# A change to a kernel

A Trainium2 kernel in Tile. Each change is traced through the code before it is run; then its result is given, and at the end why.

## The inputs

From the reference program:

~~~python
D_MODEL = 4096
BATCH = 1
SEQ = 256
DEPTH = 1
H_A = 16
QK_NOPE = 128
QK_ROPE = 64
QK_DIM_A = QK_NOPE + QK_ROPE
V_DIM_A = 128
Q_LORA = 1024
KV_LORA = 512
ROPE_THETA = 10000.0
H_B = 16
HEAD_DIM_B = 128
IDX_HEADS = 32
IDX_DIM = 64
TOPK_MAX = 256
N_BUCKETS = 32
MAX_DISTANCE = 128
Q_BLOCK = 128
EPS = 1e-6
WIDTH_A = H_A * V_DIM_A
WIDTH_B = H_B * HEAD_DIM_B
COL_SIZES = [
    Q_LORA,
    KV_LORA,
    QK_ROPE,
    H_B * HEAD_DIM_B,
    HEAD_DIM_B,
    HEAD_DIM_B,
    IDX_HEADS * IDX_DIM,
    IDX_DIM,
    IDX_HEADS,
    WIDTH_A,
    WIDTH_B,
    D_MODEL,
    D_MODEL,
]
IN_COLS = int(sum(COL_SIZES))
SPLIT_POINTS = [int(v) for v in np.cumsum(COL_SIZES)[:-1]]
kernel_name = "hybrid_mla_dsa_gated_merge"
_drawn_inputs = setup_inputs
def setup_inputs(seed: int = 0) -> dict:
    key = jax.random.key(seed)
    ks = jax.random.split(key, 20)
    f32 = jnp.float32
    nrm = lambda k, shape, fan: jax.random.normal(k, shape, f32) * (fan ** -0.5)
    gain = lambda k, n: 1.0 + 0.05 * jax.random.normal(k, (n,), f32)
    x = jax.random.normal(ks[0], (BATCH, SEQ, D_MODEL), f32)
    offset = jax.random.randint(ks[1], (BATCH, 1), 0, 1024, dtype=jnp.int32)
    positions = offset + jnp.arange(SEQ, dtype=jnp.int32)[None, :]
    return {
        "x": x,
        "positions": positions,
        "g_pre": gain(ks[2], D_MODEL),
        "w_in": nrm(ks[3], (D_MODEL, IN_COLS), D_MODEL),
        "g_q_lat": gain(ks[4], Q_LORA),
        "g_kv_lat": gain(ks[5], KV_LORA),
        "w_uq": nrm(ks[6], (Q_LORA, H_A * QK_DIM_A), Q_LORA),
        "w_ukv": nrm(ks[7], (KV_LORA, H_A * (QK_NOPE + V_DIM_A)), KV_LORA),
        "g_qn_a": gain(ks[8], QK_DIM_A),
        "g_kn_a": gain(ks[9], QK_DIM_A),
        "g_qn_b": gain(ks[10], HEAD_DIM_B),
        "g_kn_b": gain(ks[11], HEAD_DIM_B),
        "t5_bias": 0.5 * jax.random.normal(ks[12], (N_BUCKETS, H_B), f32),
        "p_a": nrm(ks[13], (WIDTH_A, D_MODEL), WIDTH_A),
        "p_b": nrm(ks[14], (WIDTH_B, D_MODEL), WIDTH_B),
        "w_o": nrm(ks[15], (D_MODEL, D_MODEL), D_MODEL),
    }
def setup_inputs(seed=0):
    import zlib
    import numpy as np
    out = dict(_drawn_inputs(seed))
    spreads = {}
    factors = {'g_pre': 3.266,
     'g_q_lat': 8.0,
     'g_kv_lat': 8.0,
     'g_qn_a': 8.0,
     'g_kn_a': 8.0,
     'g_qn_b': 8.0,
     'g_kn_b': 8.0,
     't5_bias': 3.109}
    for name, (base, spread) in spreads.items():
        noise = np.random.default_rng([zlib.crc32(name.encode()), seed]).standard_normal(out[name].shape)
        drawn = base * np.exp(spread * noise) if base else spread * noise
        out[name] = __import__('jax').numpy.asarray(drawn.astype(out[name].dtype))
    for name, factor in factors.items():
        out[name] = (out[name] * factor).astype(out[name].dtype)
    return out
~~~

## The kernel

This version passes the check below. Parts that the changes do not touch are left out, as marked.

~~~python
from collections import deque
from contextlib import ExitStack
import concourse.bass as bass
import concourse.tile as tile
from concourse import mybir
from concourse._compat import with_exitstack
from concourse.masks import make_identity
F32 = mybir.dt.float32
F32R = mybir.dt.float32r
BF16 = mybir.dt.bfloat16
I32 = mybir.dt.int32
AF = mybir.ActivationFunctionType
ALU = mybir.AluOpType
AX = mybir.AxisListType
PSUM = bass.MemoryType.PSUM
P = 128
S = 256
D = 4096
KT = D // P
# ... lines 20 to 29 left out
C_GA, C_GB, C_MA, C_MB = 6048, 8096, 10144, 14240
@with_exitstack
def kernel_body(ctx: ExitStack, tc: tile.TileContext, x, positions, g_pre, w_in, g_q_lat,
                               g_kv_lat, w_uq, w_ukv, g_qn_a, g_kn_a, g_qn_b, g_kn_b, t5_bias, p_a, p_b,
                               w_o, cst, out):
    nc = tc.nc
    xf = x[0]
    of = out[0]
    cp = ctx.enter_context(tc.tile_pool(name="consts", bufs=1))
    ident = cp.tile([P, P], F32, name="ident")
    r = cp.tile([P, 2], F32, name="r")
    cp.tile([P, (-(nc.sbuf_base + 2 * 32 + P * 4) % 512) // 4], F32, name="fill")
    big = ctx.enter_context(tc.tile_pool(name="big", bufs=1))
    rp = ctx.enter_context(tc.tile_pool(name="fill2", bufs=1, side="right"))
    rp.tile([P, 120], F32, name="fill2")
    st_stack = ExitStack()
    st = st_stack.enter_context(tc.tile_pool(name="stream", bufs=1, side="right"))
    wk_stack = ExitStack()
    cq = wk_stack.enter_context(tc.tile_pool(name="consts2", bufs=1))
    ps_acc = ctx.enter_context(tc.tile_pool(name="ps_acc", bufs=2, space=PSUM))
    ps_tr = ctx.enter_context(tc.tile_pool(name="ps_tr", bufs=2, space=PSUM))
    ps_at = ctx.enter_context(tc.tile_pool(name="ps_at", bufs=2, space=PSUM))
# ... lines 52 to 58 stand in the diff
            self.eng, self.fixed, self.rate, self.credit = eng, fixed, rate, 0.0
        def __getattr__(self, name):
            fn = getattr(self.eng, name)
            def call(*args, **kw):
                out = args[0] if args else kw["out"]
                size = out
                if name in ("tensor_reduce",):
                    size = args[1] if len(args) > 1 else kw["in_"]
                n = 1
                for v in size.shape[1:]:
                    n *= v
                self.credit -= self.fixed + n * self.rate
                return fn(*args, **kw)
            return call
    dve = Meter(nc.vector, 0.07, 1.0 / 960)
    act = Meter(nc.scalar, 0.2, 1.0 / 1400)
    def copy_scaled(dst, src, scale=None):
        if scale is None:
            act.copy(dst, src)
        else:
            act.activation(dst, src, AF.Copy, scale=scale)
    def split(hi, lo, src, g=None):
        copy_scaled(hi, src, g)
        if g is None:
            dve.tensor_tensor(lo, src, hi.bitcast(F32), op=ALU.subtract)
        else:
            dve.scalar_tensor_tensor(lo, src, g, hi.bitcast(F32), op0=ALU.mult, op1=ALU.subtract)
# ... lines 86 to 89 left out
    def split_stacked(t, src):
        for e in range(2):
            own, other = slice(64 * e, 64 * e + 64), slice(64 - 64 * e, 128 - 64 * e)
            act.copy(t[e][own], src[own])
            dve.tensor_tensor(t[e][other], src[own], t[e][own].bitcast(F32), op=ALU.subtract)
    def flat(t):
        return t.rearrange("p a t -> p (a t)")
# ... lines 97 to 108 left out
    def acquire(what):
        while held.get(what, 0) >= LIMIT[what]:
            yield
        held[what] = held.get(what, 0) + 1
# ... lines 113 to 115 left out
    def spawn(gen, ready=None, lane="prep", space=1):
        pending.append((gen, ready, lane, space))
    def step(g):
        try:
            next(g)
# ... lines 121 to 123 left out
    def tick(share=(1.4, 1.6)):
        clock["t"] += 1
        for p in list(pending) if not clock["stalled"] else ():
            gen, ready, lane, space = p
            if clock["t"] >= lanes.get(lane, 0) and (ready is None or ready()):
                pending.remove(p)
                active.append(gen)
# ... lines 131 to 134 left out
        for g in list(active):
# ... lines 136 to 138 left out
            if not step(g):
                active.remove(g)
    def idle():
        while len(active) > 1 or pending:
            yield
    def drain():
        while active or pending:
# ... lines 146 to 148 left out
    def stream(stat, w, segs, done, pre=None, each=None, now=True):
        spec = (stat, w, segs, done, pre, each)
# ... lines 151 to 154 left out
    LOOK_SPLIT, LOOK_LO, LOOK_DMA = 2, 2, 6
    def run_streams():
        units = plan
        raws, his, los = {}, {}, {}
        n = len(units)
        def dma(i):
            if i >= n or i in raws:
                return
            (_, w, segs, *_), u = units[i]
            raw = raws[i] = st.tile([P, 2, 512], F32, name="raw", bufs=4)
            for k0, k1 in ((0, 1), (1, 2)) if i == 0 else ((0, 2),):
                o = 0
                for c0, wd in segs:
                    nc.sync.dma_start(
                        raw[:, k0:k1, o:o + wd],
                        w[(u * 2 + k0) * P:(u * 2 + k1) * P, c0:c0 + wd].rearrange("(k p) c -> p k c", p=P))
# ... lines 171 to 173 left out
        def width(i):
            return sum(s[1] for s in units[i][0][2])
        def k_parts(i):
            return (slice(0, 1), slice(1, 2)) if i < 2 else (slice(0, 2),)
        def hi_part(i):
            if i >= n or i in his:
                return
            t = his[i] = st.tile([P, 2, 512], F32R, name="hi", bufs=LOOK_SPLIT + 1)
            for ks in k_parts(i):
                nc.scalar.copy(t[:, ks, :width(i)], raws[i][:, ks, :width(i)])
        def lo_part(i):
# ... lines 185 to 187 left out
            t = los[i] = st.tile([P, 2, 512], F32R, name="lo", bufs=LOOK_LO + 1)
            for ks in k_parts(i):
                nc.vector.tensor_tensor(t[:, ks, :wd], raws[i][:, ks, :wd], his[i][:, ks, :wd].bitcast(F32),
                                        op=ALU.subtract)
            raws[i] = None
# ... lines 193 to 199 left out
        h0 = his[0] = st.tile([P, 2, 512], F32R, name="hi", bufs=LOOK_SPLIT + 1)
        l0 = los[0] = st.tile([P, 2, 512], F32R, name="lo", bufs=LOOK_LO + 1)
        def load_g():
# ... lines 203 to 206 left out
            nc.vector.tensor_copy(h0[:, 0, :], raws[0][:, 0, :])
        x_half(0, load_g)
        nc.scalar.copy(h0[:, 1, :], raws[0][:, 1, :])
        for kk in range(2):
            nc.vector.tensor_tensor(l0[:, kk, :], raws[0][:, kk, :], h0[:, kk, :].bitcast(F32), op=ALU.subtract)
# ... lines 212 to 219 left out
        for i, (spec, u) in enumerate(units):
            stat, w, segs, done, pre, each = spec
            if u == 0:
                if pre is not None:
                    pre()
                while held["acc"] >= 2:
# ... lines 226 to 228 left out
                accs[id(spec)] = [acc[:, 0], acc[:, 1]], acc
            accm, acc = accs[id(spec)]
# ... lines 231 to 239 left out
            for kk in range(2):
                k = 2 * u + kk
                xh, xl = stat[1](k)
                if i == 0:
                    for m in range(2):
                        ms = slice(m * P, (m + 1) * P)
                        nc.tensor.matmul(accm[m][:, :wd], xh[:, ms], his[0][:, kk, :wd], start=k == 0, stop=False)
                        nc.tensor.matmul(accm[m][:, :wd], xl[:, ms], his[0][:, kk, :wd], start=False, stop=False)
# ... lines 248 to 251 left out
                    for m in range(2):
                        ms = slice(m * P, (m + 1) * P)
                        nc.tensor.matmul(accm[m][:, :wd], xh[:, ms], los[0][:, kk, :wd], start=False, stop=False)
                else:
                    for m in range(2):
                        ms = slice(m * P, (m + 1) * P)
                        mm3(accm[m][:, :wd], xh[:, ms], xl[:, ms], his[i][:, kk, :wd], los[i][:, kk, :wd],
                            k == 0, k == nk - 1)
                if kk == 0:
                    if each is not None:
# ... lines 262 to 264 left out
            if k == nk - 1:
                active.insert(0, done(acc))
    zeros = cq.tile([P, 512], BF16, name="zeros")
    nc.vector.memset(zeros, 0.0)
    busy_bank = ps_at.tile([P, 2, S], F32, name="at")
    def keep_busy(n):
        for _ in range(n):
            nc.tensor.matmul(flat(busy_bank), zeros[:, :P], zeros, start=True, stop=True)
# ... lines 273 to 280 left out
    def rsqrt_mean(dst, ssum, n, n_el):
        dve.tensor_scalar(dst, ssum, 1.0 / n, EPS, op0=ALU.mult, op1=ALU.add)
        nc.gpsimd.tensor_tensor(dst, dst, nhalf[:, :n_el], op=ALU.pow)
# ... lines 284 to 295 left out
    wk = wk_stack.enter_context(tc.tile_pool(name="work", bufs=1))
    b_stack = ExitStack()
    bp = b_stack.enter_context(tc.tile_pool(name="bpool", bufs=1))
# ... lines 299 to 306 left out
    def split_blocks(hi, lo, k0, tr, g0, between=None):
        if between is not None:
            between()
        for a in range(2):
            copy_scaled(hi[:, k0 + a, :], tr[:, a * S:(a + 1) * S], gcol(g0 + a))
        for a in range(2):
            dve.scalar_tensor_tensor(lo[:, k0 + a, :], tr[:, a * S:(a + 1) * S], gcol(g0 + a),
                                     hi[:, k0 + a, :].bitcast(F32), op0=ALU.mult, op1=ALU.subtract)
    xth, xtl = [], []
    for c in range(8):
        xth.append(big.tile([P, 4, S], F32R, name=f"h{c}"))
        xtl.append(big.tile([P, 4, S], F32R, name=f"l{c}"))
    stat_x = (KT, lambda k: (xth[k // 4][:, k % 4, :], xtl[k // 4][:, k % 4, :]))
    xnat = {}
    def x_dma(c, part=None):
# ... lines 322 to 325 left out
        b0, b1 = (0, 512) if part is None else (256 * part, 256 * part + 256)
# ... lines 327 to 357 left out
    def x_dma_consts():
        g2 = wk.tile([P, 2, S], F32, name="s", bufs=2)[:16, 0, :P]
        nc.gpsimd.dma_start(cst_sb, cst)
        nc.gpsimd.dma_start(g2[0:8, :], g_q_lat.rearrange("(k p) -> k p", p=P))
        nc.gpsimd.dma_start(g2[8:12, :], g_kv_lat.rearrange("(k p) -> k p", p=P))
        for i, g in ((12, g_qn_b), (13, g_kn_b), (14, g_qn_a), (15, g_kn_a)):
            nc.gpsimd.dma_start(g2[i:i + 1, :], g[None, 0:P])
# ... lines 365 to 369 left out
        for s4 in range(4):
# ... lines 371 to 374 left out
        def later():
# ... lines 376 to 445 left out
    def rope(dst, src, tab):
        tmp = wk.tile([P, 2, 2, 64], F32, name="ropetmp")
        if len(src.shape) == 3:
            tmp = tmp[:, :, 0, :]
            lo, hi = (slice(None), slice(None), slice(0, 32)), (slice(None), slice(None), slice(32, 64))
        else:
            lo = (slice(None), slice(None), slice(None), slice(0, 32))
            hi = (slice(None), slice(None), slice(None), slice(32, 64))
# ... lines 454 to 456 left out
        dve.tensor_tensor(dst, dst, tmp, op=ALU.add)
    def prep_rope():
        ang = bp.tile([P, 2, 32], F32, name="ang")
        t1 = bp.tile([P, 2, 32], F32, name="rt1")
        t2 = bp.tile([P, 2, 32], F32, name="rt2")
        sn = bp.tile([P, 2, 32], F32, name="sn")
        cs = bp.tile([P, 2, 32], F32, name="cs")
# ... lines 464 to 473 left out
        act.activation(t2, ang, AF.Sin, bias=zero1, scale=0.5)
        act.activation(cs, t1, AF.Sin, bias=zero1)
        yield
        dve.scalar_tensor_tensor(sn, t2, 2.0, cs, op0=ALU.mult, op1=ALU.mult)
        dve.scalar_tensor_tensor(t1, t2, -2.0, t2, op0=ALU.mult, op1=ALU.mult)
        dve.tensor_scalar(cs, t1, 1.0, None, op0=ALU.add)
        for m in range(2):
            for gi, tab, reps in ((0, rope_q, 2), (1, rope_k, 1)):
                g1, g2 = grot[:, gi, 0:32], grot[:, gi, 32:64]
# ... lines 483 to 492 left out
    def t5():
# ... lines 494 to 514 left out
        for g4 in range(16):
# ... lines 516 to 525 left out
            for m in range(2):
                dst = bias[:, m].rearrange("p h (b g) -> p b h g", b=4)
# ... lines 528 to 533 left out
    def evac(acc, width, scale):
        dst = yield from get_nat()
# ... lines 536 to 552 left out
        lg = ps_at.tile([P, 2, S], F32, name="at")
# ... lines 554 to 567 left out
    def done_qi(j):
        def done(acc):
# ... lines 570 to 585 left out
    def topk():
        yield
        for _ in range(TOPK // 8):
# ... lines 589 to 593 left out
        dve.tensor_scalar(score, score, -2.0e38, NEG, op0=ALU.is_gt, op1=ALU.mult)
        dve.tensor_tensor(score, score, cm, op=ALU.add)
        for h4 in range(4):
            for m in range(2):
                yield
                dst = bias[:, m, h4 * 4:(h4 + 1) * 4, :]
                dve.tensor_tensor(dst, dst, score[:, m, None, :].to_broadcast([P, 4, S]), op=ALU.add)
            state["masked"] = h4
    def softmax_pv(s, nmx, sign, vh, vl, o_dst):
# ... lines 603 to 608 left out
        for m in range(2):
            dve.tensor_scalar(s[:, m, :], s[:, m, :], sm[:, m:m + 1], None, op0=ALU.mult)
# ... lines 611 to 615 left out
        split(flat(ph), flat(pl), transpose4(lambda sc, m: s[:, m, sc * P:(sc + 1) * P]))
# ... lines 617 to 619 left out
        pv = ps_at.tile([P, 2, S], F32, name="at")
        for sc in range(2):
            mm3(pv[:, 0, :], vh[:, sc, :], vl[:, sc, :], ph[:, sc, :], pl[:, sc, :], sc == 0, sc == 1)
        release("pth")
        act.copy(o_dst, pv[:, 0, :])
# ... lines 625 to 630 left out
    def b_prep(qn, cell, j):
# ... lines 632 to 635 left out
        dve.tensor_reduce(rq, sq.rearrange("p m (h d) -> p m h d", d=P), axis=AX.X, op=ALU.add)
# ... lines 637 to 640 left out
        for hp in range(2):
            yield from acquire("qth")
            qh, ql = q_pair_tiles()
            split(flat(qh), flat(ql), transpose4(lambda a, m: qn[:, m, (hp * 2 + a) * P:(hp * 2 + a + 1) * P]),
                  gcol(G_QB))
            if hp == 0:
                dve.tensor_scalar(rq, rq, P ** -0.5, None, op0=ALU.mult)
# ... lines 648 to 652 left out
    def b_head(cell, j, hh):
# ... lines 654 to 659 left out
        lg = ps_at.tile([P, 2, S], F32, name="at")
        for m in range(2):
            ms = slice(m * P, (m + 1) * P)
# ... lines 663 to 666 left out
        for m in range(2):
            dve.scalar_tensor_tensor(s[:, m, :], lg[:, m, :], cell["rq"][:, m, hh:hh + 1], bias[:, m, h, :],
                                           op0=ALU.mult, op1=ALU.add)
# ... lines 670 to 676 left out
    def done_qb(j):
        def done(acc):
# ... lines 679 to 683 left out
            for hh in range(4):
                spawn(b_head(cell, j, hh), lane="head", space=3,
                      ready=lambda hh=hh: hh // 2 in cell and state.get("masked", -1) == 3)
            yield
        return done
    def chunk_qb(j):
        stream(stat_x, w_in, [(C_QB + 512 * j, 512)], done_qb(j))
    def gate(br, j, now=True):
        c0 = (C_GA if br == "a" else C_GB) + 512 * j
        def post(sg):
            gos = []
            for hp in range(2):
# ... lines 696 to 698 left out
                gos.append(go)
            yield
            yield
            for hp in range(2):
# ... lines 703 to 709 left out
                dve.tensor_tensor(go, tr, o, op=ALU.mult)
                h0 = 4 * j + 2 * hp
                nc.gpsimd.dma_start(go_d[0 if br == "a" else 1][:, h0:h0 + 2, :], go)
# ... lines 713 to 717 left out
        def done(acc):
# ... lines 719 to 722 left out
            for m in range(2):
                dve.scalar_tensor_tensor(sg[:, m, :], acc[:, m, :], r[:, m:m + 1], sg[:, m, :],
                                         op0=ALU.mult, op1=ALU.mult)
# ... lines 726 to 728 left out
        return stream(stat_x, w_in, [(c0, 512)], done, now=now)
# ... lines 730 to 732 left out
    def open_a():
        b_stack.close()
        A["stack"] = ExitStack()
        ap = A["ap"] = A["stack"].enter_context(tc.tile_pool(name="apool", bufs=1))
# ... lines 737 to 742 left out
    def latent(cn, i, dsth, dstl, k0, g0):
# ... lines 744 to 754 left out
        if i == 1:
            dve.tensor_tensor(A["r2"], A["ssl"][:, :, 0], A["ssl"][:, :, 1], op=ALU.add)
# ... lines 757 to 759 left out
    def done_latent(i):
        def done(acc):
# ... lines 762 to 768 left out
        return done
    stream(stat_x, w_in, [(C_CQ, 512)], done_latent(0))
    stream(stat_x, w_in, [(C_CQ + 512, 512)], done_latent(1))
    stream(stat_x, w_in, [(C_CKV, 512)], done_latent(2))
    stat_q = (8, lambda k: (A["cqh"][:, k, :], A["cql"][:, k, :]))
    stat_k = (4, lambda k: (A["ckh"][:, k, :], A["ckl"][:, k, :]))
    def a_q(qn, cell):
# ... lines 776 to 782 left out
        split(flat(qh), flat(ql), transpose4(lambda a, m: q4[:, m, a, 0:P]), gcol(G_QA))
# ... lines 784 to 788 left out
        dve.tensor_reduce(rq, sq[:, :, :384].rearrange("p m (h d) -> p m h d", d=192), axis=AX.X, op=ALU.add)
# ... lines 790 to 799 left out
        dve.tensor_scalar(rq, rq, -(192.0 ** -0.5), None, op0=ALU.mult)
        cell["rq"] = rq
        cell["q"] = (qh, ql, qre)
    def a_k(kn, cell, pr):
# ... lines 804 to 811 left out
        dve.tensor_reduce(rk, sq4, axis=AX.X, op=ALU.add)
        release("sq")
        dve.tensor_tensor(rk, rk, sskr[:, :, None].to_broadcast([P, 2, 2]), op=ALU.add)
# ... lines 815 to 818 left out
        split(vh, vl, kv4[:, :, :, P:])
# ... lines 820 to 830 left out
        while pr > 0 and ("a", 2 * pr - 1) not in started:
# ... lines 832 to 834 left out
        split(flat(kth), flat(ktl), transpose4(lambda a, m: knn[:, m, a, :]), gcol(G_KA))
# ... lines 836 to 838 left out
        split(flat(krh), flat(krl), transpose4(lambda a, m: krp[:, m, a].rearrange("p r d -> p (r d)")))
        cell["k"] = (kth, ktl, krh, krl)
        cell["v"] = (vh, vl)
    def a_head(cell, pr, a):
# ... lines 843 to 850 left out
        lg = ps_at.tile([P, 2, S], F32, name="at")
        for m in range(2):
            ms = slice(m * P, (m + 1) * P)
# ... lines 854 to 858 left out
        started.add(("a", 2 * pr + a))
        s = f32_tile()
        nmx = wk.tile([P, 2], F32, name="nmx", bufs=4)
        for m in range(2):
            dve.tensor_tensor_reduce(out=s[:, m, :], in0=lg[:, m, :], in1=cm[:, m, :],
                                     scale=cell["rq"][:, m, a:a + 1], scalar=3.0e38, op0=ALU.add, op1=ALU.min,
# ... lines 865 to 875 left out
            spawn(a_k(kn, cell, pr), ready=lambda: pr == 0 or ("a", 2 * pr - 1) in o_done)
            for a in range(2):
                spawn(a_head(cell, pr, a), lane="head", space=3,
                      ready=lambda: "q" in cell and "k" in cell)
            yield
        return (stream(stat_q, w_uq, [(384 * pr, 384)], done_q, now=False),
                stream(stat_k, w_ukv, [(512 * pr, 512)], done_k, now=False))
    started = set()
    q0, k0 = pair(0)
    plan += q0 + k0
    for pr, (br, j) in enumerate((("b", 0), ("b", 1), ("a", 0), ("b", 2), ("a", 1), ("b", 3), ("a", 2)), 1):
        g = gate(br, j, now=False)
        qu, ku = pair(pr)
        c1, c2 = GCUT
        plan += g[:c1] + qu + g[c1:c2] + ku + g[c2:]
    gate("a", 3)
# ... lines 892 to 897 stand in the diff
        A["stack"].close()
        wk_stack.close()
        F["px"] = ctx.enter_context(tc.tile_pool(name="sumpool", bufs=1))
        F["pa"] = ctx.enter_context(tc.tile_pool(name="wide", bufs=1))
    def split_w(hi, lo, src):
        nc.scalar.copy(hi, src)
# ... lines 904 to 913 stand in the diff
    def a_sums(sums, a):
        v = nc.vector.tensor_tensor
        a11, a21, a12, a22 = (a[:, :, q, :] for q in range(4))
        s1, s2, s4 = (sums[:, :, q, :] for q in range(3))
        v(s1, a21, a22, op=ALU.add)
        v(a21, a21, a11, op=ALU.subtract)
        v(s2, s1, a11, op=ALU.subtract)
        v(s4, a12, s2, op=ALU.subtract)
    def pair_of(q, p):
        return flat(F[q][p // 2][:, 2 * (p % 2):2 * (p % 2) + 2, :])
    def pack(ps, t, tiles=None):
        n = len(ps)
        a = t[:, 0:512 * n].rearrange("p (c q t) -> p c q t", c=n, q=4)
        sums = t[:, 512 * n:896 * n].rearrange("p (c q t) -> p c q t", c=n, q=3)
        hl = {q: [pair_of(q, p) for p in ps] for q in "hl"}
        for i in range(n):
# ... lines 930 to 936 stand in the diff
        for i in range(n):
            nc.vector.tensor_tensor(hl["l"][i][:, P:2 * P], a[:, i, 1, :], hl["h"][i][:, P:2 * P].bitcast(F32),
                                    op=ALU.subtract)
        nc.vector.tensor_tensor(xl, sums, xh.bitcast(F32), op=ALU.subtract)
    def wraw():
        return F["pa"].tile([P, 4, 512], F32, name="wraw", bufs=3)
    def out_sig(d, sg, b):
        nc.gpsimd.dma_start(sig_d[d][:, 512 * b:512 * b + 512].rearrange("(m p) c -> p m c", p=P), sg)
    def done_ma(b):
        def done(acc):
            if b == 0:
                yield from idle()
                open_wide()
            sg = wraw()[:, 0:2, :]
            for m in range(2):
                nc.scalar.activation(sg[:, m, :], acc[:, m, :], AF.Sigmoid, scale=r[:, m:m + 1])
# ... lines 953 to 955 left out
        return done
    def each_pack(u):
        cc = {4: 0, 10: 1, 1: 2, 7: 3}.get(u)
        if cc is not None:
            pack((4 * cc, 4 * cc + 2), flat(wraw()))
    for b in range(2):
        units_b = stream(stat_x, w_in, [(C_MA + 512 * b, 512)], done_ma(b), each=each_pack if b else None, now=False)
        plan += units_b[::2] + units_b[1::2]
    sched = []
    def block(w, c0, order, end, npairs=16, base=0, sets="cs"):
        seq = [(u[0], int(u[1:])) if isinstance(u, str) else u for u in order]
        b = {"w": w, "c0": c0, "end": end, "base": base, "sets": sets, "on": set(), "c": None, "s": None, "ev": None}
        prods = [i for i, u in enumerate(seq) if u[0] in "sp"]
        last_s = max([i for i in prods if seq[i][0] == "s"], default=None)
        for i, (kind, p) in enumerate(seq):
            sched.append({"kind": kind, "p": p, "b": b if kind in "sp" else None, "last_s": i == last_s,
                          "last": i == prods[-1], "at": prods.index(i) if i in prods else None})
    def bank_set(which):
        if which == "c":
            tr = [bank() for _ in range(2)]
            at = [flat(ps_at.tile([P, 2, S], F32, name="at")) for _ in range(2)]
            return [tr[0], tr[1], at[0], at[1]]
        t = [ps_acc.tile([P, 2, 512], F32, name="acc") for _ in range(2)]
        return [t[0][:, 0], t[0][:, 1], t[1][:, 0], t[1][:, 1]]
    def banks_c(b):
        if b["c"] is None:
            b["c"] = dict(zip(QUARTERS, bank_set(b["sets"][0])))
        return b["c"]
    def banks_s(b):
        if b["s"] is None:
            b["s"] = dict(zip(("p1", "p7", "p5", "p6"), bank_set(b["sets"][1])))
        return b["s"]
# ... lines 988 to 1004 stand in the diff
            row = (2 * p + kk) * P
            nc.sync.dma_start(flat(t[:, 2 * q:2 * q + 2, :]), b["w"][row:row + P, b["c0"]:b["c0"] + 1024])
    def new_a(c):
# ... lines 1008 to 1047 stand in the diff
                nc.vector.tensor_tensor(lo, src, hi.bitcast(F32), op=ALU.subtract)
            return
        raw = raws[i]
        if kind == "s":
            t = tops[i] = wsum()
            v = nc.vector.tensor_tensor
            v(t[:, 0:2, :], raw[:, 3, None, :].to_broadcast([P, 2, 512]), raw[:, 1:3, :], op=ALU.subtract)
            v(t[:, 2, :], raw[:, 1, :], t[:, 1, :], op=ALU.subtract)
            v(raw[:, 3, :], raw[:, 0, :], t[:, 2, :], op=ALU.subtract)
        h = his[i] = F["pa"].tile([P, 4, 512], F32R, name="whi", bufs=3)
        l = los[i] = F["pa"].tile([P, 4, 512], F32R, name="wlo", bufs=3)
# ... lines 1059 to 1066 stand in the diff
        new = id(o) not in b["on"]
        b["on"].add(id(o))
        mm3(o, ah, al, bh, bl, new, stop)
    def unit_s(i, u):
        b = u["b"]
        p = b["base"] + u["p"]
        h, l = pair_of("h", p), pair_of("l", p)
        xh, xl = SUMS[p]
        bh, bl, th, tl = his[i], los[i], hits[i], lots[i]
        sb = banks_s(b)
        def q(t, j):
            return t[:, j * P:(j + 1) * P]
        end = u["last_s"]
        product(b, sb["p5"], q(xh, 0), q(xl, 0), th[:, 1, :], tl[:, 1, :], end)
        product(b, sb["p6"], q(xh, 1), q(xl, 1), th[:, 2, :], tl[:, 2, :], end)
        product(b, sb["p7"], q(h, 1), q(l, 1), th[:, 0, :], tl[:, 0, :], end)
        product(b, sb["p1"], q(h, 0), q(l, 0), bh[:, 2, :], bl[:, 2, :], end)
        cb = banks_c(b)
        product(b, cb[0, 0], q(h, 2), q(l, 2), bh[:, 0, :], bl[:, 0, :], False)
        product(b, cb[0, 1], q(xh, 2), q(xl, 2), bh[:, 1, :], bl[:, 1, :], False)
        product(b, cb[1, 0], q(h, 3), q(l, 3), bh[:, 3, :], bl[:, 3, :], False)
    def unit_p(i, u, after=None):
        b = u["b"]
        cb = banks_c(b)
        for m, h in QUARTERS:
            for kk in range(2):
                k = 2 * (b["base"] + u["p"]) + kk
                ah, al = F["h"][k // 4][:, k % 4, m * P:(m + 1) * P], F["l"][k // 4][:, k % 4, m * P:(m + 1) * P]
# ... lines 1095 to 1104 stand in the diff
        v(e[0, 1], s["p6"], e[0, 0], op=ALU.add)
        v(e[1, 0], s["p7"], e[0, 1], op=ALU.add)
        v(e[0, 1], s["p5"], e[0, 1], op=ALU.add)
        v(e[1, 1], s["p5"], e[1, 0], op=ALU.add)
    def sum_late(b, m, h, cs=slice(0, 512)):
        e = b["ev"][m, h]
# ... lines 1111 to 1117 stand in the diff
    def end_sig(d, c0):
        def end(b):
            def finish(m):
                for h in range(2):
                    e = b["ev"][m, h]
                    nc.scalar.activation(e, e, AF.Sigmoid, scale=r[:, m:m + 1])
                    nc.gpsimd.dma_start(sig_d[d][m * P:(m + 1) * P, c0 + 512 * h:c0 + 512 * h + 512], e)
            later.append((2, lambda: join(b, 1)))
            later.append((3, lambda: finish(0)))
            later.append((5, lambda: finish(1)))
        return end
    mixed = "p3 p5 s0 s1 p7 s2 s4 p9 s6 p11 s8 s10 p13 s12 s14 p15".split()
    gates = [(1, 0)] + [(d, cb) for cb in range(1, 4) for d in range(2)]
    for n, (d, cb) in enumerate(gates):
        order = mixed
        if n == 0:
            order = "p1 p3 s0 k1 p5 s2 p7 s4 p9 s6 p11 s8 s10 p13 s12 s14 p15".split()
        if n == len(gates) - 1:
# ... lines 1136 to 1180 stand in the diff
        nc.gpsimd.dma_start(b["ev"][m, h], at_out(xf, b["c0"], m, h), accum_op=ALU.add)
    def end_out(b):
        def finish():
            for q in QUARTERS:
                add_x(b, *q)
            for q in QUARTERS:
                nc.gpsimd.dma_start(at_out(of, b["c0"], *q), b["ev"][q])
        later.append((2, lambda: join(b, 1)))
        later.append((3, finish))
# ... lines 1190 to 1196 stand in the diff
            order = "p3 p5 s0 s1 p7 s2 s4 p9 s6 s8 p11 s10 s12 s14 p13 p15".split()
        block(w_o, 1024 * cb, order, end_out if cb < 3 else None, sets=("sc", "cs")[cb % 2])
    def on_unit(u):
# ... lines 1200 to 1240 stand in the diff
                    sums_early(b)
                    if b["end"] is None:
                        for q in QUARTERS:
                            add_x(b, *q)
            elif u["kind"] == "p" and u["last"] and b["end"] is None:
                def after(m, h):
                    for q in range(2) if (m, h) == (1, 1) else (None,):
                        cs = slice(0, 512) if q is None else slice(256 * q, 256 * q + 256)
# ... lines 1249 to 1255 stand in the diff
            if b is not None and u["last"] and b["end"] is not None:
                b["end"](b)
            for d in (raws, tops, los, hits, lots):
                d.pop(i, None)
    def pre(*fs):
        def go():
            for f, i in fs:
                f(i)
        return go
    at_end[-5] = pre((raw_dma, 0))
    at_end[-3] = pre((raw_dma, 1))
    at_end[-2] = pre((prep, 0))
    at_end[-1] = pre((raw_dma, 2), (prep, 1))
    ctx.enter_context(tc.manual_schedule())
    run_streams()
    drain()
    st_stack.close()
    run_wide()
def _constants():
# ... lines 1275 to 1277 left out
    for b in range(N_BUCKETS):
        if b == 0:
            thr[b] = -1.0e9
        elif b < half:
# ... lines 1282 to 1289 left out
_INS = ["x", "positions", "g_pre", "w_in", "g_q_lat", "g_kv_lat", "w_uq", "w_ukv", "g_qn_a", "g_kn_a",
        "g_qn_b", "g_kn_b", "t5_bias", "p_a", "p_b", "w_o"]
def kernel(**inputs):
# ... lines 1293 to 1300 left out
    for name, a in feeds:
        arrays[f"in_{name}"] = a
        args.append(nc.dram_tensor(f"in_{name}", a.shape, _mybir.dt.from_np(a.dtype), kind="ExternalInput").ap())
    o = nc.dram_tensor("out_0", (1, S, D), F32, kind="ExternalOutput").ap()
# ... lines 1305 to 1308 left out
~~~

## The check

Each version is built for the chip and then run in the instruction-level simulator with its race detector on. The run must end, and the outputs must be finite and agree with the reference within bounds. A version can fail by a data race, a semaphore race, a deadlock, NaN or inf, wrong values, a read of memory that it has not written, or a refusal by the build. The simulator fills memory that was never written with NaN and refuses most reads of bytes that still belong to an earlier tile. Tile gives a tile its slot at its first write; tiles of one tag take their slots in the order in which the code first writes them, while other ready work may be reordered; a deadlock over slots is found when the kernel is built. The race detector takes semaphore waits and drains, with what follows from them, as order. Queue order serves between TensorE's matmuls and transposes, except in the row-tile case below; on another engine it does not order a compute instruction's write after an earlier compute instruction's read, whatever the distance. It also counts as data races, when nothing orders them, two engines on one PSUM bank and 32-partition quadrant, reads included; two matmuls from different row tiles of one tiling mode into one bank and quadrant; and two Pool instructions in which different Q7 cores both read or both write the same 16 partitions, the cores being counted from each operand's start partition. A wait on an engine's compute instruction covers its earlier compute instructions. Most reads of SBUF or PSUM bytes last written under another tensor's name are refused, padding included.

## Change 1, to the kernel above

~~~diff
--- before.py
+++ after.py
@@ -52,7 +52,8 @@
     dp = ctx.enter_context(tc.tile_pool(name="scratch", bufs=1, space=bass.MemoryType.DRAM))
     ob_d = dp.tile([P, NH, S], F32, name="ob_d")
     go_d = [dp.tile([P, NH, S], F32, name=f"go_d{i}") for i in range(2)]
-    mt_d = dp.tile([P, KT, S], F32, name="mt_d")
+    mt_d = [dp.tile([P, KT, S], F32R, name=f"mt_d{i}") for i in range(2)]
+    ms_d = [dp.tile([P, 9, 3, P], F32R, name=f"ms_d{i}") for i in range(2)]
     sig_d = [dp.tile([S, D], F32, name=f"sig_d{i}") for i in range(2)]
     class Meter:
         def __init__(self, eng, fixed, rate):
@@ -892,6 +893,7 @@
     F = {"h": xth, "l": xtl}
     SUMS = {}
     EXTRA = 1
+    PACKED_HEADS = (6, 10, 12, 14)
     QUARTERS = [(m, h) for m in range(2) for h in range(2)]
     wide_stack = ExitStack()
     def open_wide():
@@ -904,10 +906,9 @@
         nc.vector.tensor_tensor(lo, src, hi.bitcast(F32), op=ALU.subtract)
     def wsum():
         return F["pa"].tile([P, 3, 512], F32, name="wsum")
-    def sum_tiles(ps):
-        name = 8 if EXTRA in ps else ps[0] // 4
-        pool = F["px" if name < 8 else "py"]
-        hl = [pool.tile([P, len(ps), 3, P], F32R, name=f"{q}{name}") for q in ("xh", "xl")]
+    def sum_tiles(g):
+        ps = (4 * g, 4 * g + 2) if g < 4 else (EXTRA,)
+        hl = [F["px" if g < 4 else "py"].tile([P, len(ps), 3, P], F32R, name=f"{q}{g}") for q in ("xh", "xl")]
         for i, p in enumerate(ps):
             SUMS[p] = flat(hl[0][:, i]), flat(hl[1][:, i])
         return hl
@@ -930,7 +931,7 @@
             nc.vector.tensor_tensor(t[:, 512 * i:512 * i + 512], hl["h"][i].bitcast(F32), hl["l"][i].bitcast(F32),
                                     op=ALU.add)
         a_sums(sums, a)
-        xh, xl = sum_tiles(ps) if tiles is None else tiles
+        xh, xl = tiles or sum_tiles(4 if EXTRA in ps else ps[0] // 4)
         for i in range(n):
             nc.scalar.copy(hl["h"][i][:, P:2 * P], a[:, i, 1, :])
         nc.scalar.copy(xh, sums)
@@ -988,17 +989,14 @@
     raws, tops, his, los, hits, lots = {}, {}, {}, {}, {}, {}
     asked = set()
     def raw_dma(i):
-        if i >= len(sched) or i in asked:
+        if i >= len(sched) or i in asked or sched[i]["kind"] not in "spg":
             return
         asked.add(i)
         u = sched[i]
         kind, p, b = u["kind"], u["p"], u["b"]
-        if kind not in "spgm":
-            return
         t = raws[i] = wraw()
-        if kind in "gm":
-            src = go_d[p // 2][:, 8 * (p % 2):8 * (p % 2) + 8, :] if kind == "g" else mt_d[:, 8 * p:8 * p + 8, :]
-            nc.sync.dma_start(flat(t), src.rearrange("p k t -> p (k t)"))
+        if kind == "g":
+            nc.sync.dma_start(flat(t), flat(go_d[p // 2][:, 8 * (p % 2):8 * (p % 2) + 8, :]))
             return
         for kk in range(2):
             q = 1 - kk if kind == "s" else kk
@@ -1008,40 +1006,51 @@
         F["h"][c] = big.tile([P, 4, S], F32R, name=f"h{c}")
         F["l"][c] = big.tile([P, 4, S], F32R, name=f"l{c}")
         return F["h"][c], F["l"][c]
-    def sum_parts():
-        return [F["pb"].tile([P, 3, 512], F32R, name=q, bufs=F["nsum"]) for q in ("whs", "wls")]
+    def tail_set():
+        return F["pb"].tile([P, 6, 512], F32R, name="set1")
+    def sum_parts(b):
+        F["nset"] = 1 - F.get("nset", 1)
+        if F["nset"] and b["w"] is not p_a and b["w"] is not p_b:
+            t = tail_set()
+            return t[:, 0:3], t[:, 3:6]
+        F["nset"] = 0
+        return [F["pb"].tile([P, 3, 512], F32R, name=f"set0{q}") for q in "hl"]
+    def branch_set():
+        if "set" not in F:
+            F["set"] = tail_set()
+        return F["set"]
+    def misc():
+        return branch_set()[:, 0:4].bitcast(F32)
+    def evc():
+        return F["pb"].tile([P, 512], F32, name="evc", bufs=2)
+    def quarter_tiles():
+        return [evc(), evc()] + [branch_set()[:, i].bitcast(F32) for i in (4, 5)]
     def prep(i):
         if i >= len(sched) or i in his:
             return
         u = sched[i]
         kind, p = u["kind"], u["p"]
         his[i] = None
-        if kind == "t":
+        if kind in "tl":
             return
         if kind == "k":
             pack((p,), flat(wsum()), F.pop("late", None))
             return
-        if kind in "gm":
-            raw = flat(raws[i])
+        if kind in "gd":
+            raw = flat(raws[i]) if kind == "g" else flat(misc())
             hl = [new_a(2 * p + q) for q in range(2)]
             parts = [(flat(hl[q][0]), flat(hl[q][1]), raw[:, 1024 * q:1024 * q + 1024]) for q in range(2)]
-            if kind == "m" or p % 2:
-                n = 1 if (kind, p) == ("m", 3) else 2
-                ps = (4 * p, 4 * p + 2)
-                w = flat(wsum())
-                rc = raw.rearrange("p (c q t) -> p c q t", c=2, q=8)
-                xh, xl = sum_tiles(ps)
-                if n == 1:
+            ps = [q for q in range(2) if 4 * p + 2 * q in (PACKED_HEADS if kind == "g" else (12,))]
+            if ps:
+                n, c = len(ps), slice(ps[0], ps[-1] + 1)
+                xh, xl = sum_tiles(p)
+                if kind == "d":
                     F["late"] = xh[:, 1:2], xl[:, 1:2]
-                todo = [(w[:, 0:384 * n], rc[:, 0:n, 0:4], xh[:, 0:n], xl[:, 0:n])]
-                if kind == "m" and EXTRA // 4 == p:
-                    i = EXTRA % 4 // 2
-                    eh, el = sum_tiles((EXTRA,))
-                    todo.append((w[:, 768:1152], rc[:, i:i + 1, 4:8], eh, el))
-                for t, a, eh, el in todo:
-                    sums = t.rearrange("p (c q t) -> p c q t", q=3, t=P)
-                    a_sums(sums, a)
-                    parts.insert(0, (eh, el, sums))
+                w = flat(wsum())[:, 0:384 * n]
+                a_sums(w.rearrange("p (c q t) -> p c q t", q=3, t=P),
+                       raw.rearrange("p (c q t) -> p c q t", c=2, q=8)[:, c, 0:4])
+                parts.insert(0, (xh[:, c].rearrange("p c q t -> p (c q t)"),
+                                 xl[:, c].rearrange("p c q t -> p (c q t)"), w))
             for hi, _, src in parts:
                 nc.scalar.copy(hi, src)
             for hi, lo, src in parts:
@@ -1059,8 +1068,7 @@
         n = 3 if kind == "s" else 4
         split_w(h[:, :n, :], l[:, :n, :], raw[:, :n, :])
         if kind == "s":
-            ht, lt = sum_parts()
-            hits[i], lots[i] = ht, lt
+            ht, lt = hits[i], lots[i] = sum_parts(u["b"])
             split_w(ht, lt, t)
             split_w(h[:, 3, :], l[:, 3, :], raw[:, 3, :])
     def product(b, o, ah, al, bh, bl, stop):
@@ -1095,10 +1103,10 @@
                 product(b, cb[m, h], ah, al, his[i][:, 2 * kk + h, :], los[i][:, 2 * kk + h, :], u["last"] and kk == 1)
             if after is not None:
                 after(m, h)
-    def ev_tiles(name="ev"):
-        return {q: F["pb"].tile([P, 512], F32, name=f"{name}{i}") for i, q in enumerate(QUARTERS)}
+    def ev_tiles():
+        return [F["pb"].tile([P, 512], F32, name=f"ev{i}") for i in range(4)]
     def sums_early(b):
-        e = b["ev"] = ev_tiles("ew" if b["w"] is p_b else "ev")
+        e = b["ev"] = dict(zip(QUARTERS, quarter_tiles() if b["w"] is p_b else ev_tiles()))
         s = b["s"]
         v = nc.vector.tensor_tensor
         nc.scalar.copy(e[0, 0], s["p1"])
@@ -1111,7 +1119,11 @@
         nc.vector.tensor_tensor(e[:, cs], b["c"][m, h][:, cs], e[:, cs], op=ALU.add)
     def join(b, m):
         for h in range(2):
-            t = F["pb"].tile([P, 512], F32, name="evc", bufs=2)
+            if b["w"] is p_a:
+                t = F["px"].tile([P, 2, 3, P], F32R, name="xh2" if h == 0 else "xl2")
+                t = t.rearrange("p c q t -> p (c q t)")[:, 0:512].bitcast(F32)
+            else:
+                t = evc()
             nc.scalar.copy(t, b["c"][m, h])
             nc.gpsimd.dma_start(b["ev"][m, h], t, accum_op=ALU.add)
     later = []
@@ -1136,45 +1148,85 @@
             order = mixed[:15] + ["g0", "p15"]
         block(w_in, (C_MA, C_MB)[d] + 1024 * cb, order, end_sig(d, 1024 * cb), sets=("cs", "sc")[n % 2])
     def load_sig(d, cb):
-        t = F["sig"] = F["pb"].tile([P, 4, 512], F32, name="misc")
-        for m in range(2):
-            nc.gpsimd.dma_start(flat(t[:, 2 * m:2 * m + 2, :]), sig_d[d][m * P:(m + 1) * P, 1024 * cb:1024 * cb + 1024])
-    def end_branch(b):
+        for m in range(2):
+            nc.gpsimd.dma_start(flat(misc()[:, 2 * m:2 * m + 2, :]),
+                                sig_d[d][m * P:(m + 1) * P, 1024 * cb:1024 * cb + 1024])
+    def times_sig(e, m):
+        for h in range(2):
+            nc.vector.tensor_tensor(e[m, h], e[m, h], misc()[:, 2 * m + h, :], op=ALU.mult)
+    def end_pa(b):
+        def finish(m):
+            times_sig(b["ev"], m)
+            if m == 1:
+                load_sig(1, b["c0"] // 1024)
+        F["merged"] = b["ev"]
+        later.append((2, lambda: join(b, 1)))
+        later.append((3, lambda: finish(0)))
+        later.append((5, lambda: finish(1)))
+    def end_pb(b):
         def finish():
-            for m, h in QUARTERS:
-                nc.vector.tensor_tensor(e[m, h], e[m, h], F["sig"][:, 2 * m + h, :], op=ALU.mult)
-                if b["w"] is p_b:
+            for m in range(2):
+                times_sig(b["ev"], m)
+                for h in range(2):
                     a = F["merged"][m, h]
-                    nc.vector.tensor_tensor(a, a, e[m, h], op=ALU.add)
-            if b["w"] is p_a:
-                F["merged"] = e
-        e = b["ev"]
+                    nc.vector.tensor_tensor(a, a, b["ev"][m, h], op=ALU.add)
         for q in QUARTERS:
             sum_late(b, *q)
         later.append((1, finish))
     def transpose_merged(cb):
         banks = bank_set("c")
         e = F["merged"]
-        t = F["pb"].tile([P, 4, 512], F32, name="misc")
         for j2 in range(4):
             for a in range(2):
                 for m in range(2):
                     j = 2 * j2 + a
                     nc.tensor.transpose(banks[j2][:, a * S + m * P:a * S + (m + 1) * P],
                                         e[m, j // 4][:, (j % 4) * P:(j % 4 + 1) * P], ident)
-            nc.scalar.copy(t[:, j2, :], banks[j2])
-        nc.gpsimd.dma_start(mt_d[:, 8 * cb:8 * cb + 8, :].rearrange("p k t -> p (k t)"), flat(t))
+            if cb == 3:
+                nc.scalar.copy(misc()[:, j2, :], banks[j2])
+        if cb < 3:
+            later.append((1, lambda: keep_merged(cb, banks)))
+    def keep_merged(cb, banks):
+        hi, lo = branch_set()[:, 0:4], [t.bitcast(F32R) for t in quarter_tiles()]
+        sums = [(i, 2 * i, sum_tiles(0), cb) for i in range(2)]
+        sums[1] = (1, 2) + sums[0][2:]
+        if EXTRA // 4 == cb:
+            sums.append((0, EXTRA % 4, sum_tiles(4), 4))
+        for i, j, (xh, xl), _ in sums:
+            a_sums(xl[:, i:i + 1].bitcast(F32), banks[j].rearrange("p (c q t) -> p c q t", c=1, q=4))
+        packed = [j for _, j, *_ in sums]
+        js = sorted(range(4), key=lambda j: j in packed)
+        for j in js:
+            nc.scalar.copy(hi[:, j], banks[j])
+        for _, _, (xh, xl), g in sums[:1] + sums[2:]:
+            nc.scalar.copy(xh, xl.bitcast(F32))
+        for j in js:
+            nc.vector.tensor_tensor(lo[j], banks[j], hi[:, j].bitcast(F32), op=ALU.subtract)
+        for _, _, (xh, xl), g in sums[:1] + sums[2:]:
+            nc.vector.tensor_tensor(xl, xl.bitcast(F32), xh.bitcast(F32), op=ALU.subtract)
+        nc.gpsimd.dma_start(flat(mt_d[0][:, 8 * cb:8 * cb + 8, :]), flat(hi))
+        for j in range(4):
+            nc.gpsimd.dma_start(flat(mt_d[1][:, 8 * cb + 2 * j:8 * cb + 2 * j + 2, :]), lo[j])
+        for _, _, hl, g in sums[:1] + sums[2:]:
+            for q in range(2):
+                n = hl[q].shape[1]
+                nc.gpsimd.dma_start(ms_d[q][:, 2 * g:2 * g + n], hl[q])
+    def load_merged(c):
+        for q, t in enumerate(new_a(c)):
+            nc.gpsimd.dma_start(flat(t), flat(mt_d[q][:, 4 * c:4 * c + 4, :]))
+        for g in {0: (0, 4), 2: (1,), 4: (2,)}.get(c, ()):
+            for q, t in enumerate(sum_tiles(g)):
+                nc.gpsimd.dma_start(t, ms_d[q][:, 2 * g:2 * g + t.shape[1]])
     for cb in range(4):
-        oa = f"p0 p1 p2 t{cb - 1} p3 s4 p5 s6 p7".split()
-        ob = "p0 p1 p2 s4 p3 s6 p5 p7".split()
+        oa = f"p0 p1 p2 t{cb - 1} p3 p4 p5 s6 p7".split()
+        ob = "p0 p1 s2 p3 s4 p5 s6 p7".split()
         if cb == 0:
-            oa = "p0 p1 g1 p2 p3 p5 g2 s4 s6 p7".split()
-            ob = "p0 p1 g3 p2 p3 s4 p5 s6 p7".split()
+            oa = "p0 p1 g1 p2 p3 g2 p4 p5 g3 s6 p7".split()
         elif cb == 3:
-            oa = "p0 p1 p2 t2 p3 s4 p5 m0 s6 p7".split()
-            ob = "p0 p1 p2 s4 p3 m1 p5 s6 p7".split()
-        block(p_a, 1024 * cb, oa, end_branch, sets="sc")
-        block(p_b, 1024 * cb, ob, end_branch, base=8, sets="cs")
+            oa = "p0 p1 p2 t2 p3 l0 p4 l1 p5 s6 p7".split()
+            ob = "p0 l2 p1 l3 s2 p3 l4 s4 l5 p5 s6 p7".split()
+        block(p_a, 1024 * cb, oa, end_pa, sets="sc")
+        block(p_b, 1024 * cb, ob, end_pb, base=8, sets="cs")
     def at_out(ap, c0, m, h):
         return ap[m * P:(m + 1) * P, c0 + 512 * h:c0 + 512 * h + 512]
     def add_x(b, m, h):
@@ -1190,7 +1242,7 @@
     for cb in range(4):
         order = mixed
         if cb == 0:
-            order = "p3 p5 t3 p7 m2 p9 s0 s1 p11 s2 s4 m3 p13 s6 s8 p14 s10 s12 p15".split()
+            order = "p3 p5 t3 p7 p9 d3 s0 s1 p11 s2 s4 p13 s6 s8 p14 s10 s12 p15".split()
         elif cb == 1:
             order = mixed[:4] + ["k14"] + mixed[4:]
         elif cb == 3:
@@ -1200,41 +1252,32 @@
         b = u["b"]
         if b["w"] is p_a and u["at"] == 6:
             load_sig(0, b["c0"] // 1024)
-        if b["w"] is p_b and u["at"] == 2:
-            load_sig(1, b["c0"] // 1024)
-    def open_pb(n):
-        if n:
-            F["pbs"].close()
-        else:
-            F["py"] = ctx.enter_context(tc.tile_pool(name="sumpool2", bufs=1, side="right"))
-        F["pbs"] = ctx.enter_context(ExitStack())
-        F["pb"] = F["pbs"].enter_context(tc.tile_pool(name=f"wide2{n}", bufs=1, side="right"))
-        F["nsum"] = 1 if n == 1 else 2
-        if n == 1:
-            sum_parts(), ev_tiles("ev"), ev_tiles("ew")
     def run_wide():
-        open_pb(0)
-        first = {id(w): next(i for i, u in enumerate(sched) if u["b"] is not None and u["b"]["w"] is w)
-                 for w in (p_a, w_o)}
+        F["py"] = ctx.enter_context(tc.tile_pool(name="sumpool2", bufs=1, side="right"))
+        F["pb"] = ctx.enter_context(tc.tile_pool(name="wide2", bufs=1, side="right"))
+        units = [i for i, u in enumerate(sched) if u["b"] is not None]
+        loads = [i for i, u in enumerate(sched) if u["kind"] in "spg"]
+        done = 1
         for i, u in enumerate(sched):
             b = u["b"]
-            if i == first[id(p_a)] + 5:
-                open_pb(1)
-            if i == first[id(w_o)] + 4:
-                open_pb(2)
             if b is not None:
                 on_unit(u)
-            prep(i + 2)
-            for j in range(3, 6):
-                raw_dma(i + j)
-            for n, f in list(later):
-                later.remove((n, f))
-                if n > 1:
-                    later.append((n - 1, f))
-                else:
-                    f()
+                upto = next((j for j in units if j > i and sum(i < k <= j for k in units) == 2), len(sched) - 1)
+                while done < upto:
+                    done += 1
+                    prep(done)
+                for j in [j for j in loads if j > done][:3]:
+                    raw_dma(j)
+                for n, f in list(later):
+                    later.remove((n, f))
+                    if n > 1:
+                        later.append((n - 1, f))
+                    else:
+                        f()
             if u["kind"] == "t":
                 transpose_merged(u["p"])
+            elif u["kind"] == "l":
+                load_merged(u["p"])
             elif u["kind"] == "s":
                 unit_s(i, u)
                 if u["last_s"]:
@@ -1249,7 +1292,7 @@
                         sum_late(b, m, h, cs)
                         nc.sync.dma_start(at_out(of, b["c0"], m, h)[:, cs], b["ev"][m, h][:, cs])
                 unit_p(i, u, after)
-            elif u["kind"] == "p" and u["last"] and b["w"] in (w_in, w_o):
+            elif u["kind"] == "p" and u["last"] and b["w"] is not p_b:
                 unit_p(i, u, lambda m, h, b=b: join(b, 0) if (m, h) == (0, 1) else None)
             elif u["kind"] == "p":
                 unit_p(i, u)
~~~

### Trace

**Step 1. Hunks.**
- Scratch: `mt_d` becomes two F32R DRAM tiles; `ms_d` is new, two tiles of [P, 9, 3, P].
- `PACKED_HEADS = (6, 10, 12, 14)`.
- `sum_tiles(g)`: indexed by group; tags `xh{g}`, `xl{g}` in `px`, group 4 in `py`.
- `pack`: calls `sum_tiles(4 or ps[0] // 4)`.
- `raw_dma`: kind `m` is removed.
- `tail_set`, `sum_parts(b)`, `branch_set`, `misc`, `evc`, `quarter_tiles`: new tags `set1`, `set0h`, `set0l`; `prep` gains kinds `l` and `d`.
- `sum_parts` takes the block.
- `ev_tiles`, `sums_early`: `p_b` uses `quarter_tiles()`.
- `join`: `p_a` stages through tags `xh2`, `xl2`.
- `load_sig`, `end_pa`, `end_pb`, `transpose_merged`, `keep_merged`, `load_merged`, new orders.
- `w_o` order for cb 0: `d3` replaces `m2` and `m3`.
- `run_wide`: one pool `wide2`, lookahead counted in product units.
- `join(b, 0)` now also runs for `p_a`.

**Step 2. Packed pairs.** Does every `s` unit find sums? `p_a` uses only `s6`, pair 6. `p_b` uses `s2 s4 s6` with base 8, pairs 10, 12, 14. In `prep`, g0 tests 0 and 2 and finds none; g1 finds 6 (`xh1[:, 1]`); g2 finds 10; g3 finds 12 and 14. The unpacked pairs 4 and 8 run as `p4` and `p0`. The sets agree.

**Step 3. `join` for `p_a`.** `F["px"].tile([P, 2, 3, P], F32R, name="xh2")` asks for the tags `xh2` and `xl2`. `px` is opened with `bufs=1`. The same tags come from `sum_tiles(2)`: `name=f"{q}{g}"`, pool `px`. Trace cb 0:
- `g2` is prepared in the `oa` block. It allocates tile A under `xh2` and sets `SUMS[10] = flat(hl[0][:, 1]), flat(hl[1][:, 1])`, written by `nc.scalar.copy(hi, src)`.
- At `p7`, the last unit, `b["w"] is not p_b` holds, so `join(b, 0)` allocates tile B under `xh2` and writes it with `nc.scalar.copy(t, b["c"][m, h])`. `join(b, 1)` allocates tile C two units later.
- `ob` for cb 0 is `p0 p1 s2 ...`. `unit_s` with p = 8 + 2 = 10 reads `xh, xl = SUMS[p]`, which is tile A.
- `SUMS[10]` is next assigned by `load_merged(2)`? Its map is `{0: (0, 4), 2: (1,), 4: (2,)}`, so group 2 returns only at `l4` in cb 3. Every `s2` of `p_b`, in all four blocks, reads A.

So B needs the single slot while A has readers later in program order. A is released only after `s2` of `p_b` cb 3.

**Step 4. Check of the group index.** Is pair 10 in group 2? `ps = (4 * g, 4 * g + 2)` gives (8, 10) for g = 2. For `g2`, `ps = [1]`, `c = slice(1, 2)`, and `xh, xl = sum_tiles(p)` with p = 2. Only `[:, 1]` of A is written: flat elements 384 to 767. `join` uses elements 0 to 511 of its own tile, which overlaps that range, and it is a new tile in any case. The conflict of step 3 stands.

**Step 5. Is there a cycle?** B's first write waits for A's release.
- A's release needs the matmuls of `s2` in `p_b` cb 0 to cb 3.
- `p_b` cb 0 has `sets="cs"`; `p_a` has `sets="sc"`, so the `c` banks of `p_a` are the two `acc` tiles (`bufs=2`), and the `s` banks of `p_b` are two new `acc` tiles.
- `unit_s` of `s2` writes `sb["p6"]` from `q(xh, 1)` into such a new `acc` tile. It needs the slot of a `p_a` `c` tile.
- The `p_a` tile `t[0]` holds quarters (0, 0) and (0, 1); its readers include `nc.scalar.copy(t, b["c"][m, h])` in `join(b, 0)`, the first writes of B under `xh2` and `xl2`. `t[1]` is read by the first writes of C.
- Chain: copy into B waits for A's release; A's release waits for `s2` matmuls; those wait for an `acc` slot; the slot waits for the copy into B or C.

No reordering breaks this, since every edge is a slot or data dependence. A cycle over slots is found at build time.

**Step 6. `l4` against `s2` in cb 3.** The order is `p0 l2 p1 l3 s2 p3 l4`. `load_merged(4)` runs in its own turn of the loop, after `s2`, and replaces h4, l4 (pairs 8, 9) and `SUMS[8]`, `SUMS[10]`. All are consumed by then. `l5` replaces pairs 10 and 11 after `s2` and `p3`. `l2` reallocates `xh1` after `s6` of `p_a` cb 3. These orders show that `xh2` stays live through the branch phase, while `xh0` is the free tag that `keep_merged` takes.

**Step 7. Refusals while the kernel is traced.** A refusal could come before scheduling.
- `keep_merged` calls `a_sums` on PSUM: `v(s1, a21, a22, op=ALU.add)` has `a21` and `a22` both cut from `banks[j]`. The Trainium skill, "PSUM — Partial Sum Buffer", states that a VectorE instruction may take at most one tensor input from PSUM, and that with two the second is read as zeros without an error. `v(a21, a21, a11, ...)` and the first line both break this rule. The earlier callers pass SBUF data. This code is reached at `t0` in cb 1. If the build enforces the rule when the instruction is emitted, it refuses here, before slots are scheduled on exit from the context.
- `v(s2, s1, a11)` and `v(s4, a12, s2)` have one PSUM input each and are legal.
- `banks[j].rearrange("p (c q t) -> p c q t", c=1, q=4)` gives 512 = 1·4·128; the shape fits.
- `sums = [... sum_tiles(0) ... for i in range(2)]` allocates `xh0` twice, and `sums[1]` then reuses the first pair. The second pair is never written and takes no slot, but `SUMS[0]` points to it until `l0`; no unit reads pair 0 sums in between.

**Step 8. F32R DMAs.** `mt_d`, `ms_d` and the `new_a` tiles are F32R destinations. The Trainium skill, "DMA: Bandwidth & Descriptors", states that a float32r destination always casts and that casting needs GpSimd. All these transfers use `nc.gpsimd.dma_start`, which satisfies it. The accumulating DMA in `join` also sits on GpSimd.

**Step 9. Indices.** `ms_d[q][:, 2g:2g+n]` covers 0:2, 2:4, 4:6 for cb 0 to 2 and 8:9 for group 4, inside 9 rows; the loads read the same ranges. `mt_d` rows 0 to 23 are written by t0 to t2 and read by l0 to l5. `d3` reads `misc()` filled by `t3`. In `w_o`, `sum_parts` may take a new `set1` tile; two flips are needed, and `d3` is prepared before the second `s` unit's `prep`. `evc` has two slots shared by `quarter_tiles` calls that follow each other in order.

**Step 10. Weighing.** Two faults show in the printed lines. The slot cycle on `xh2` and `xl2` is certain but appears at scheduling. The two PSUM inputs in `a_sums` are an operand combination that the hardware rules forbid, and the instruction is emitted during tracing, ahead of scheduling. The forecast is a refusal by the build, with the deadlock as the next outcome if that instruction is let through.

Verdict before the run: the build refuses it (chance of passing: 3 in 100).

### Result

The version was refused by the build.

~~~text
AssertionError: tensor_tensor: in0 and in1 cannot both be in PSUM; an instruction reads at most one non-scalar input from PSUM (copy one to SBUF first)
  line 1276, in run_wide: f()
  line 1188, in <lambda>: later.append((1, lambda: keep_merged(cb, banks)))
  line 1196, in keep_merged: a_sums(xl[:, i:i + 1].bitcast(F32), banks[j].rearrange("p (c q t) -> p c q t", c=1, q=4))
  line 919, in a_sums: v(s1, a21, a22, op=ALU.add)
~~~

## Trying a fix

Step 7 found this: line 1196 passes `banks[j]` to `a_sums`, and line 919 adds two PSUM views. SBUF copies are needed, also for the later `hi` and `lo` reads. Step 3's `xh2` cycle needs a staging tile outside live sums; `evc()` tiles are short-lived.

~~~diff
--- before.py
+++ after.py
@@ -1120,9 +1120,5 @@
     def join(b, m):
         for h in range(2):
-            if b["w"] is p_a:
-                t = F["px"].tile([P, 2, 3, P], F32R, name="xh2" if h == 0 else "xl2")
-                t = t.rearrange("p c q t -> p (c q t)")[:, 0:512].bitcast(F32)
-            else:
-                t = evc()
+            t = evc()
             nc.scalar.copy(t, b["c"][m, h])
             nc.gpsimd.dma_start(b["ev"][m, h], t, accum_op=ALU.add)
@@ -1193,5 +1189,8 @@
         if EXTRA // 4 == cb:
             sums.append((0, EXTRA % 4, sum_tiles(4), 4))
-        for i, j, (xh, xl), _ in sums:
+        w = wsum()
+        for n, (i, j, (xh, xl), _) in enumerate(sums):
+            nc.scalar.copy(w[:, n, :], banks[j])
+            banks[j] = w[:, n, :]
             a_sums(xl[:, i:i + 1].bitcast(F32), banks[j].rearrange("p (c q t) -> p c q t", c=1, q=4))
         packed = [j for _, j, *_ in sums]
~~~

At most three packed banks fit the three rows of `wsum`, and the in-place `a21` update reaches both `hi` and `lo` through the replaced list entries. The `wsum` slot is free at that point, and `evc` tiles end with their accumulating DMA before `quarter_tiles` is next called, so no slot cycle is seen. Remaining risk: the F32R scratch transfers, space in left-out lines, and numerical bounds, none of which this run has reached yet. Chance of passing: 72 in 100.

The patched version passed the check.

The run confirms that the kernel builds and computes correctly; a chip was not tried. The second hunk, in `keep_merged`, cures the refusal by placing `a_sums` inputs and its in-place `a21` update in SBUF. It gives up reading the packed banks directly, while `hi` and `lo` still read the other banks from PSUM, and it shares the single `wsum` slot with `prep`. The `join` hunk gives up staging apart from `evc`. Both hunks ran together, so neither the step 3 cycle nor the need for that hunk is proven.

## Why change 1 failed

The deciding rule is the one that the message gives: an instruction reads at most one non-scalar input from PSUM. The Trainium skill, "PSUM — Partial Sum Buffer", states the same limit for VectorE. The call is queued at `t0` and fires from `later` at the following `p3`, while the kernel is still being traced. `a_sums` itself is unchanged: in the passing kernel its callers hand it SBUF data, from `wraw()` and `wsum()`, and that protected its lines.

On a chip. The build refuses this version, so no program exists and nothing reaches a chip.

The trace in hindsight. Step 7 decided it. Its open doubt, whether the build enforces the rule when the instruction is emitted, was a guess about the builder; the result settles it. The second offending line, `v(a21, a21, a11, ...)`, was not reached. Step 9 is false in one clause: two flips are not needed, since each `p_b` call of `sum_parts` leaves `F["nset"] = 0`, so `s0` of `w_o` already takes a new `set1` tile. `d3` is prepared just before it, and the error did not bear on the verdict. Step 7 is also inexact where it says that `SUMS[0]` keeps the unwritten pair of `t0` until `l0`: `t1` and `t2` call `sum_tiles(0)` again and replace the entry. No unit reads it in between, so nothing follows from this. Step 10 calls the slot cycle of steps 3 to 5 certain, but it was not run; the patched version removes it by staging in `evc()`, so its pass is consistent with the cycle and does not show it. Step 7 took `bank()`, defined in left-out lines, as PSUM, which the message confirms; step 5 relied on `mm3`, also left out.

To carry over. When a change gives a helper a new caller whose operand is a PSUM bank instead of an SBUF tile, check each VectorE instruction inside the helper for two tensor inputs in PSUM, whether both are cut from that operand or one comes from another bank. A VectorE instruction may take at most one tensor input from PSUM; pointer scalars do not count, nor do the inputs of the `MATCH_VALUE_LOAD` + `FIND_INDEX_8` and `MATCH_VALUE_LOAD` + `MATCH_REPLACE_8` pairs.
